# A change to a kernel

A Trainium2 kernel in Tile for eight cores. Each change is traced through the code before it is run; then its result is given, and at the end why.

## The inputs

From the reference program:

~~~python
D_MODEL = 1024
BATCH = 1
SEQ = 512
DEPTH = 2
CHUNK = 64
Q_BLOCK = 128
CONV_K = 4
EPS = 1e-6
GLA_HEADS = 4
GLA_DK = 64
GLA_DV = 128
GLA_QK = GLA_HEADS * GLA_DK
GLA_WIDTH = GLA_HEADS * GLA_DV
GLA_GATE_RANK = 16
GLA_GATE_TEMP = 16.0
DIFF_HEADS = 4
DIFF_DH = 64
DIFF_DV = 2 * DIFF_DH
DIFF_QK = DIFF_HEADS * 2 * DIFF_DH
DIFF_WIDTH = DIFF_HEADS * DIFF_DV
MIX_WIDTH = GLA_WIDTH + DIFF_WIDTH
GLA_CONV_WIDTH = 2 * GLA_QK + GLA_WIDTH
SPLIT_SIZES = (GLA_QK, GLA_QK, GLA_WIDTH, GLA_GATE_RANK, GLA_WIDTH,
               DIFF_QK, DIFF_QK, DIFF_WIDTH, DIFF_WIDTH)
IN_WIDTH = 2 * GLA_QK + 2 * GLA_WIDTH + GLA_GATE_RANK + 2 * DIFF_QK + 2 * DIFF_WIDTH
DEPTH_2 = 1
CHUNK_2 = 128
A_WIDTH = D_MODEL
A_HEADS = 8
A_HEAD_DIM = A_WIDTH // A_HEADS
B_WIDTH = D_MODEL
B_GROUPS = 16
B_GROUP_DIM = B_WIDTH // B_GROUPS
CONV_WIDTH = 3
D_FF = ((8 * D_MODEL // 3 + 127) // 128) * 128
N_IN = 2 * A_WIDTH + 3 * B_WIDTH + 2 * D_MODEL
_drawn_inputs = setup_float32
def setup_float32(seed=0):
    out = dict(first_inputs(seed))
    for name, value in second_inputs(seed + 1).items():
        if name != "x":
            out[name + "_2"] = value
    return out
def setup_float32(seed=0):
    import zlib
    import numpy as np
    out = dict(_drawn_inputs(seed))
    spreads = {}
    factors = {'norm_g': 7.128,
     'w_gk': 3.165,
     'b_gk': 8.0,
     'gla_norm_g': 8.0,
     'qn_g': 8.0,
     'kn_g': 8.0,
     'lam_q1': 5.909,
     'lam_k1': 4.574,
     'lam_q2': 4.798,
     'lam_k2': 6.183,
     'diff_norm_g': 8.0,
     'sgu_norm_2': 200.0,
     'sgu_b_2': 200.0,
     'ffn2_norm_2': 83.912,
     'ffn1_norm_2': 8.0,
     'ffn1_w_in_2': 2.867,
     'ffn1_w_out_2': 2.875,
     'mix_norm_2': 5.925}
    for name, (base, spread) in spreads.items():
        noise = np.random.default_rng([zlib.crc32(name.encode()), seed]).standard_normal(out[name].shape)
        drawn = base * np.exp(spread * noise) if base else spread * noise
        out[name] = __import__('jax').numpy.asarray(drawn.astype(out[name].dtype))
    for name, factor in factors.items():
        out[name] = (out[name] * factor).astype(out[name].dtype)
    return out
def setup_inputs():
    return {k: jnp.asarray(v).astype(jnp.bfloat16) for k, v in setup_float32(0).items()}
~~~

## The kernel

This version passes the check below. Parts that the changes do not touch are left out, as marked.

~~~python
import math
import concourse.bass as bass
from concourse import mybir
from concourse.masks import make_identity
AF = mybir.ActivationFunctionType
ALU = mybir.AluOpType
AX = mybir.AxisListType
F32, BF, F16 = mybir.dt.float32, mybir.dt.bfloat16, mybir.dt.float16
G8 = [list(range(8))]
ALL = ("core_a", "core_b", "hbm")
T = 512
SC1 = 1.0 / 16.0
H = 256
# ... lines 14 to 35 left out
class Ev:
    def __init__(self):
        self.t = None
class Sched:
    def __init__(self, slots, w=0.12, wp=0.12):
        self.free = {}
        self.w, self.wp = w, wp
        self.slots = {k: [0.0] * n for k, n in slots.items()}
# ... lines 44 to 49 left out
    def step(self, c, t):
        try:
            c[4] = c[2].send(None if c[4] is None else t)
            c[3] = t
            self.chains.append(c)
        except StopIteration:
            pass
    def pick(self, chains):
        best = None
        for c in chains:
            op = c[4]
            t = c[3]
            if isinstance(op, Ev):
                if op.t is None:
# ... lines 64 to 77 left out
            if best is None or c2[:3] < best[:3]:
                best = c2
        return best
    def run(self, stop=None, until=None):
        drain = False
        while self.chains:
            best = None
            if drain or (stop is not None and stop.t is not None):
# ... lines 86 to 89 left out
            if best is None:
                best = self.pick(self.chains)
            assert best is not None, "no chain can go on"
            c = best[3]
            if until is not None and not drain and len(best) == 5 and best[4] > until:
# ... lines 95 to 98 left out
            if isinstance(op, Ev) or len(op) == 2:
# ... lines 100 to 108 left out
                self.slots[a].append(end + 0.2)
            c[5] += len(acq) - len(rel)
            self.step(c, end + 0.2)
def O(eng, dur, fn, acq=None, rel=None):
    return (eng, dur, fn, acq or "", rel or "")
def kernel(tc, ins, outs):
    nc = tc.nc
    out = outs[0]
    PE, ACT, DVE, POOL, SP = nc.tensor, nc.scalar, nc.vector, nc.gpsimd, nc.sync
    ET = mybir.EngineType
    SET_LE = "natural_log_exp_and_others"
    with tc.sbuf_pool(name="sb", bufs=1) as pool, tc.psum_pool(name="ps", bufs=1) as pp, tc.manual_schedule(
        engines={ET.Activation, ET.SP, ET.PE, ET.DVE, ET.Pool}
    ):
        uid = [0]
        def sb(shape, dt=F32, tag=None, bufs=1):
            uid[0] += 1
            nm = f"{tag or 't'}_{uid[0]}"
            return pool.tile(shape, dt, name=nm, tag=tag or nm, bufs=bufs)
        def tmpf(tag, shape=(128, H), dt=F32, bufs=2):
            return sb(list(shape), dt, tag=tag, bufs=bufs)
        def psA(shape=(128, 512), dt=F32):
            uid[0] += 1
            return pp.tile(list(shape), dt, name=f"pa{uid[0]}", tag="A", bufs=5)
        def psB(shape=(128, 512), dt=F32):
            uid[0] += 1
            return pp.tile(list(shape), dt, name=f"pb{uid[0]}", tag="B", bufs=3)
        def hsl(h):
            return slice(H * h, H * h + H)
        GA = "R p f -> S p R f"
        GR = "R p f -> S (R p) f"
        A2A = "R p S f -> S p R f"
        def xchg(*items):
            with tc.collective(replica_groups=G8, shared_outs=[o for o, _, _ in items], sems=len(items)) as cc:
                incs = []
                for n, (o, i, kind) in enumerate(items):
                    kw = dict(rearrange=kind) if kind == A2A else dict(repeat=kind)
                    incs.append(cc.remote_dma_broadcast_einops(o, i, remote_sem=cc.sems[n], **kw))
                for n, (o, _, _) in enumerate(items):
                    cc.wait_inc(cc.sems[n], incs[n], acquire=[o])
        x_tok = sb([128, 4, 1024], BF, tag="xtok")
        def load_x(c):
            SP.dma_start(
                out=x_tok[:, 2 * c : 2 * c + 2, :],
                in_=ins["x"][0, 256 * c : 256 * c + 256, :].rearrange("(c p) d -> p c d", p=128),
            )
        rowsC = sb([8, 128], BF)
# ... lines 156 to 169 left out
        win = [sb([128, 8, 512], BF, tag=f"W{i}") for i in range(2)]
# ... lines 171 to 232 left out
        def sigm(dst, src, scale=-1.0):
            ACT.activation(dst, src, AF.Exp, scale=scale)
            ACT.activation(dst, dst, AF.Ln, bias=1.0)
            ACT.activation(dst, dst, AF.Exp, scale=-1.0)
# ... lines 237 to 244 left out
        def xtr(g, k2s):
            for k2 in k2s:
                pX = psA([128, 2, H], BF)
# ... lines 248 to 259 left out
                if k2 % 2:
                    ACT.activation(sdst, dst, AF.Square)
# ... lines 262 to 292 left out
        def c_ada(lj):
            for l, j in lj:
# ... lines 295 to 299 left out
                yield O("PE", 0.45, mm, "B")
                yield O("DVE", 0.07, lambda: DVE.tensor_copy(adat[:], pm[0][:]), None, "B")
# ... lines 302 to 327 left out
                    yield O("DVE", 0.07, lambda: DVE.tensor_copy(sh16[:, l : l + 1], mod[:, l, 0:1]))
# ... lines 329 to 392 left out
        def c_par_gla(ev):
            yield O("DVE", 0.14, lambda: DVE.tensor_scalar(nwgk[:], wgk[:], -1.0, None, op0=ALU.mult))
            yield O("DVE", 0.07, lambda: DVE.tensor_scalar(nbgk[:], colB[:, 24:26], -1.0, None, op0=ALU.mult))
            def dg(l, j):
# ... lines 397 to 402 left out
                return O(
                    "ACT",
                    0.3,
                    lambda: ACT.activation(diag[:, l, j, :], id16[:], AF.Copy, scale=colB[:, 8 * l + j : 8 * l + j + 1]),
# ... lines 407 to 410 left out
            yield O("DVE", 0.07, lambda: DVE.tensor_scalar(gcol8[:], colB[:, 16:18], 0.125, None, op0=ALU.mult))
        def c_par_gla2():
            for j in range(8):
                yield O(
                    "ACT", 0.3, lambda: ACT.activation(diag[:, 1, j, :], id16[:], AF.Copy, scale=colB[:, 8 + j : 9 + j])
# ... lines 416 to 430 left out
        def c_par_diff2(ev):
# ... lines 432 to 448 left out
            yield O("PE", 0.3, mm, "B")
            yield O("ACT", 0.2, lambda: ACT.activation(lexp[:], pL[0][:], AF.Exp), None, "B")
# ... lines 451 to 472 left out
        def scale_hi(t):
            cs = slice(128 * t, 128 * t + 128)
            for k in range(8):
                if t == 2:
                    ACT.activation(whi[:, k, cs], win[0][:, k, cs], AF.Copy, scale=gsall[:, k, :])
# ... lines 478 to 496 left out
        for t in range(2):
            cs = slice(128 * t, 128 * t + 128)
            p = psA()
# ... lines 500 to 506 left out
            if t == 0:
# ... lines 508 to 510 left out
                ACT.activation(ln0[:], pss0[:], AF.Ln, scale=1.0 / 1024.0, bias=cst[:, 2:3])
                rB = sb([128, T], F32, tag="rB0")
                ACT.activation(rB[:], ln0[:], AF.Exp, scale=-0.5)
# ... lines 514 to 519 left out
                    shall[0][:, k, :],
                    start=(k == 0),
                    stop=(k == 7),
                )
        params()
        DVE.tensor_copy(bias[:], bias_ps[:])
        def late0(S, evt):
            for t in range(2):
                evt[t][0].t = evt[t][1].t = 0.0
            def one(t):
                p = [None]
                for q in range(4):
                    def mm():
                        if q == 0:
                            p[0] = psA()
                        for k in (2 * q, 2 * q + 1):
                            PE.matmul(
                                p[0][:],
                                whi[:, k, 128 * t : 128 * t + 128],
                                xall[:, k, :],
# ... lines 540 to 546 stand in the diff
                yield from c_ada([(0, 2), (1, 1), (1, 0), (1, 2)])
            def xt():
                p = [None]
                def mm():
                    p[0] = psB([128, 512], BF)
                    for c in range(4):
                        PE.transpose(p[0][:, 128 * c : 128 * c + 128], xo[:, c, :], idb[:])
                yield O("PE", 0.45, mm, "B")
                yield O("ACT", 0.6, lambda: ACT.activation(xT0[:], p[0][:], AF.Copy), None, "B")
            S.add(0, one(2))
            S.add(4, one(3))
            S.add(2, misc(), 5.5)
            S.add(2, xt(), 9.0)
        def c_sigm(buf, prio=0):
            yield O("ACT", 0.52, lambda: ACT.activation(buf, buf, AF.Exp, scale=-1.0))
            yield O("ACT", 0.52, lambda: ACT.activation(buf, buf, AF.Ln, bias=1.0))
            yield O("ACT", 0.52, lambda: ACT.activation(buf, buf, AF.Exp, scale=-1.0))
# ... lines 564 to 570 stand in the diff
                PE.matmul(p[0][:], ones_b[:], sq[:], start=True, stop=True)
            yield O("PE", 0.2, mm, "B")
            yield evz
            yield O("DVE", 0.4, lambda: DVE.scalar_tensor_tensor(zsg[:], zt, zbias, zs, op0=ALU.add, op1=ALU.mult))
# ... lines 575 to 583 stand in the diff
                0.36,
                lambda: ACT.activation(ln[:], p[0][:], AF.Ln, scale=1.0 / 128.0, bias=cst[:, 2:3]),
                None,
                "B",
            )
            yield O("ACT", 0.31, lambda: ACT.activation(ln[:], ln[:], AF.Exp, scale=-0.5))
            t = yield O("DVE", 0.34, lambda: DVE.tensor_tensor(og, ln[:], zsg[:], op=ALU.mult))
            evdone.t = t
        Sst = sb([64, 8, 128], F32, tag="wlo")
        qk0 = sb([128, 2, 2, T], F16, tag="dqk0")
        qk1 = sb([128, 2, T], F16, tag="dqk1")
        vTs = sb([128, 4, 128], F16, tag="dvT")
        zsA = sb([128, T], F32, tag="zs")
        qvA = sb([128, 2, T], F16, tag="gqv2")
        kvA = sb([128, 4, 192], F16, tag="gkv")
        avA = sb([128, 8], F32, tag="gav")
        prT = sb([128, 4, 2, T], F16, tag="xtok")
        prA = [[prT[:, i, m] for m in range(2)] for i in range(4)]
        smA = sb([128, 4, 2], F32, tag="dsm")
        nmA = sb([128, 4, 2], F32, tag="dnm")
        def arm_tiles(l):
            d = {}
            for n in ("w2", "w3", "w4", "w5"):
                d[n] = sb([128, T], F32, tag=n)
            d["gsg"] = sb([128, 2, T], F32, tag="gsg")
            d["gkd"] = sb([128, T], F16, tag="gkd")
            d["gl"] = sb([16, T], F16, tag="gl")
            d["s16"] = [sb([64, 4, 128], F16, tag="gS16", bufs=2) for _ in range(2)]
            d["rc"] = [sb([128, 2], F32, tag="drc", bufs=2) for _ in range(2)]
# ... lines 613 to 618 stand in the diff
            yield O("ACT", 0.52, lambda: ACT.activation(buf, buf, AF.Exp, scale=-1.0))
            yield O("ACT", 0.52, lambda: ACT.activation(buf, buf, AF.Ln, bias=1.0))
            yield O("ACT", 0.52, lambda: ACT.activation(buf, buf, AF.Exp, scale=-1.0))
        def c_z(h, tmp, bias, evt, evz):
            z = zsA[:, hsl(h)]
            yield evt
            yield O(
                "DVE",
                0.25,
                lambda: DVE.tensor_scalar(z, tmp[3][:, hsl(h)], bias[:, 3:4], -44.0, op0=ALU.add, op1=ALU.max),
            )
            yield O("ACT", 0.31, lambda: ACT.activation(z, z, AF.Exp, scale=-1.0))
# ... lines 631 to 643 stand in the diff
                yield O(
                    "DVE", 0.2, lambda: DVE.tensor_scalar(gl[:, hs_], tmp[2][0:16, hs_], bias[0:16, 2:3], None, op0=ALU.add)
                )
                py = [None]
                def mm():
                    py[0] = psA([128, H])
                    PE.matmul(py[0][:], nwgk[:, l, :], gl[:, hs_], start=True, stop=True)
                yield O("PE", 0.2, mm, "A")
                yield O(
                    "DVE",
                    0.38,
                    lambda: DVE.tensor_scalar(y[:, hs_], py[0][:], nbgk[:, l : l + 1], 40.0, op0=ALU.add, op1=ALU.min),
                )
                yield O("ACT", 0.31, lambda: ACT.activation(y[:, hs_], y[:, hs_], AF.Exp))
                yield O("ACT", 0.31, lambda: ACT.activation(y[:, hs_], y[:, hs_], AF.Ln, bias=1.0))
                yield O(
                    "DVE",
                    0.38,
                    lambda: DVE.scalar_tensor_tensor(
                        sp[:, hs_], py[0][:], nbgk[:, l : l + 1], y[:, hs_], op0=ALU.add, op1=ALU.max
                    ),
                    None,
                    "A",
# ... lines 667 to 679 left out
                evdf[h].t = yield O(
                    "ACT", 0.31, lambda: ACT.activation(df[64:128, hs_], df[64:128, hs_], AF.Exp, scale=1.0 / 16.0)
                )
                yield O(
                    "ACT", 0.1, lambda: ACT.activation(avA[0:64, n4], cs3[0:64, n4, 63], AF.Exp, scale=-1.0 / 16.0)
                )
            def g_conv(h):
# ... lines 687 to 699 left out
                def mm():
                    p[0] = psA([128, 2, H])
# ... lines 702 to 710 left out
                yield O("PE", 1.2, mm, "A")
                s = sg[:, h, :].rearrange("p (t c) -> p t c", t=2)
                yield O("DVE", 0.6, lambda: DVE.tensor_scalar(s, p[0][:], -44.0, None, op0=ALU.max))
                yield from c_sigm(sg[:, h, :])
                evc[h].t = yield O(
                    "DVE", 0.6, lambda: DVE.tensor_tensor(qvA[:, :, hs_], p[0][:], s, op=ALU.mult), None, "A"
                )
            def g_kv(h):
# ... lines 719 to 733 left out
                        k0 = H * h + 128 * c
                        PE.transpose(pT[0][:, c, 0:64], kd[64:128, k0 : k0 + 128], id16[64:128, 64:128])
                yield O("PE", 0.45, tr, "B")
                evkv[h].t = yield O(
                    "DVE", 0.28, lambda: DVE.tensor_copy(kvA[:, 2 * h : 2 * h + 2, :], pT[0][:]), None, "B"
                )
            def g_states(h):
                yield evkv[h]
                if h:
                    yield evs[0][3]
                pu = []
                def um():
                    for _ in range(2):
                        pu.append(psB([64, 2, 128]))
                    for n in range(4):
                        c, s = 2 * h + n // 2, (n % 2) * 64
                        PE.matmul(
                            pu[n % 2][:, n // 2, :],
                            kvA[s : s + 64, c, 0:64],
                            kvA[s : s + 64, c, 64:192],
# ... lines 754 to 761 stand in the diff
                    g = 4 * h + n
                    yield O("ACT", 0.2, lambda: ACT.activation(S16[:, n, :], Sst[:, g, :], AF.Copy))
                    t = yield O(
                        "PE",
                        0.1,
                        lambda: PE.matmul(
                            po[h][0][:, 64 * n : 64 * n + 64],
                            S16[:, n, :],
                            qvA[0:64, 0, 64 * g : 64 * g + 64],
                            start=True,
                            stop=True,
                        ),
                    )
                    if n == 3:
                        evo[h].t = t
                for n in range(4):
                    S.add(1 + 6 * h, rd(n))
                for n in range(4):
                    g = 4 * h + n
                    def upd():
# ... lines 782 to 788 left out
                    evs[h][n].t = yield O("DVE", 0.26, upd, None, "BB" if n == 3 else None)
            evs = [[Ev() for _ in range(4)] for _ in range(2)]
            ctx = dict(evt=evt, evd=evd)
            stop = stages[0](S, ctx)
            evpar = Ev()
# ... lines 794 to 798 left out
            for h in range(2):
# ... lines 800 to 804 left out
                S.add(1 + 6 * h, g_states(h))
                S.add(
                    1 + 6 * h,
                    c_tail(
                        po[h],
                        tmp[3][:, hs_],
                        bias[:, 3:4],
                        zsA[:, hs_],
                        gcol8[:, l : l + 1],
                        0.125,
                        og[h][:],
                        evo[h],
                        evz[h],
                        evd[h],
                        tl["ts"][h],
                    ),
                )
            S.run(stop)
            yield
            for st in stages[1:]:
# ... lines 825 to 835 stand in the diff
                yield evgq
                if h == 0:
                    yield O("DVE", 0.07, lambda: DVE.tensor_tensor(b2[:], bias[:, 0:1], gqk[:, l : l + 1], op=ALU.mult))
                evq2[h].t = yield O(
                    "DVE",
                    0.25,
                    lambda: DVE.tensor_scalar(
                        t2[:, hs_], tmp[0][:, hs_], gqk[:, l : l + 1], b2[:], op0=ALU.mult, op1=ALU.add
                    ),
                )
            def g_norm(h):
                hs_ = hsl(h)
                sq = tl[("w2", "w3")[h]][:]
                if l:
                    sq = sq.bitcast(BF)[:, 0:T]
                rr = tl[("w4", "w5")[h]]
                rr3 = rr[:].rearrange("p (t c) -> p t c", t=2)
                yield evt[0][h]
                yield evt[1][h]
                for t in range(2):
                    yield O(
                        "ACT",
                        0.36,
                        lambda: ACT.activation(
                            sq[:, H * t : H * t + H], tmp[t][:, hs_], AF.Square, bias=bias[:, t : t + 1]
                        ),
                    )
                p = [None]
# ... lines 864 to 870 stand in the diff
                    lambda: ACT.activation(rr[:], p[0][:], AF.Ln, scale=1.0 / 64.0, bias=cst[:, 2:3]),
                    None,
                    "B",
                )
                yield O("ACT", 0.52, lambda: ACT.activation(rr[:], rr[:], AF.Exp, scale=-0.5))
                yield evq2[h]
                dst = qk1[:, :, hs_] if l else rr3
                yield O("DVE", 0.36, lambda: DVE.tensor_tensor(dst[:, 0, :], t2[:, hs_], rr3[:, 0, :], op=ALU.mult))
                e = yield O(
                    "DVE",
                    0.36,
                    lambda: DVE.scalar_tensor_tensor(
                        dst[:, 1, :], tmp[1][:, hs_], bias[:, 1:2], rr3[:, 1, :], op0=ALU.add, op1=ALU.mult
                    ),
                )
                if l == 0:
                    yield O("ACT", 0.55, lambda: ACT.activation(qk0[:, 0, :, hs_], rr3, AF.Copy))
                    e = yield O(
                        "DVE",
                        0.6,
# ... lines 891 to 893 left out
            def g_v(h):
# ... lines 895 to 897 left out
                    "DVE", 0.25, lambda: DVE.tensor_scalar(v16[:, hs_], tmp[2][:, hs_], bias[:, 2:3], None, op0=ALU.add)
# ... lines 899 to 904 left out
                yield O("PE", 0.25, tr, "B")
                evv[h].t = yield O(
                    "DVE", 0.2, lambda: DVE.tensor_copy(vTs[:, 2 * h : 2 * h + 2, :], pT[0][:]), None, "B"
                )
            def g_scores(i, m, evp):
# ... lines 910 to 918 left out
                def mm():
                    ps[0] = psA()
# ... lines 921 to 926 left out
                yield O("PE", (0.00085 * 3 if l == 0 else 0.00085) * n + 0.2, mm, "A")
                yield O(
                    "DVE",
                    0.08 + n / 980.0,
                    lambda: DVE.tensor_reduce(
                        nmA[:, i, m : m + 1], ps[0][:, 0:n], axis=AX.X, op=ALU.max, negate=True
                    ),
                )
                evp.t = yield O(
                    "ACT",
                    0.25 + n / 1200.0,
                    lambda: ACT.activation(
                        prA[i][m][:, 0:n],
                        ps[0][:, 0:n],
                        AF.Exp,
                        bias=nmA[:, i, m : m + 1],
                        accum_out=smA[:, i, m : m + 1],
                    ),
                    None,
                    "A",
                )
            cnt = [[], []]
# ... lines 949 to 956 stand in the diff
                yield O("DVE", 0.08, lambda: DVE.reciprocal(rc[:], smA[:, i, :]))
                yield O(
                    "DVE", 0.08, lambda: DVE.tensor_tensor(rc[:, 1:2], rc[:, 1:2], nlam[:, l : l + 1], op=ALU.mult)
                )
                def dd():
                    for m in range(2):
                        DVE.tensor_scalar(D[:, m, :], id16[:], rc[:, m : m + 1], None, op0=ALU.mult)
                yield O("DVE", 0.33, dd)
                pa = [None]
                def mm():
                    pa[0] = psB([128, 4, 128])
                    for j in range(i + 1):
                        for m in range(2):
                            PE.matmul(
                                pa[0][:, j, :],
                                prA[i][m][:, 128 * j : 128 * j + 128],
                                D[:, m, :],
                                start=(m == 0),
                                stop=(m == 1),
                            )
                yield O("PE", 0.22 * (i + 1), mm, "B")
                yield O(
                    "DVE",
                    0.07 + 0.133 * (i + 1),
                    lambda: DVE.tensor_copy(aT[:, 0 : i + 1, :], pa[0][:, 0 : i + 1, :]),
                    None,
                    "B",
                )
                ic = 128 * (i - 2 * h)
# ... lines 986 to 993 stand in the diff
                cnt[h].append(t)
                if len(cnt[h]) == 2:
# ... lines 996 to 1002 stand in the diff
                    zsA[:, hs_],
                    zg[:, l : l + 1],
                    1.0,
                    og[h][:],
                    evo[h],
                    evz[h],
# ... lines 1009 to 1023 stand in the diff
            evgq, evnl = Ev(), Ev()
            if l == 0:
                S.add(0, c_par_diff(evgq))
                S.add(3, c_par_diff2(evnl))
            else:
                evgq.t = evnl.t = 0.0
            for h in range(2):
                S.add(0 + 6 * h, g_q2(h))
                S.add(0 + 6 * h, g_norm(h))
                S.add(3 + 6 * h, g_v(h))
                S.add(5 + 4 * h, c_z(h, tmp, bias, evt[3][h], evz[h]))
                for i in (2 * h, 2 * h + 1):
                    for m in range(2):
                        S.add(1 + 6 * h, g_scores(i, m, evp[i][m]))
                    S.add(1 + 6 * h, g_av(i, evp[i]))
                S.add(0 + 6 * h, tail(h))
            S.run(stop)
            yield
            for st in stages[1:]:
                S.run(st(S, ctx))
                yield
        def make_arms(l, tmp, bias, stages):
            og = [sb([128, H], F16, tag="og", bufs=2) for _ in range(2)]
            tl = arm_tiles(l)
            g = gla(l, tmp, bias, og, stages, tl)
            d = diff(l, tmp, bias, og, stages, tl)
# ... lines 1050 to 1084 left out
        def c_send(h, x32, gcol, D, prio, extra=()):
            xs = tmpf("xs", dt=F16)
            D["evx"], D["evs"] = Ev(), Ev()
            yield O("DVE", 0.26, lambda: DVE.tensor_scalar(xs[:], x32[:], gcol, None, op0=ALU.mult))
            sq = tmpf("sqx", dt=BF)
            r = sb([1, H], F32, tag="ssr", bufs=2)
            def ssq():
                p = [None]
                def mm():
                    p[0] = psB([1, H])
                    PE.matmul(p[0][:], ones_b[:, 0:1], sq[:], start=True, stop=True)
                yield O("PE", 0.15, mm, "B")
                yield O("ACT", 0.33, lambda: ACT.activation(r[:], p[0][:], AF.Copy), None, "B")
            yield O("ACT", 0.31, lambda: ACT.activation(sq[:], x32[:], AF.Square))
# ... lines 1099 to 1105 left out
        def c_norm(D, sc, epscol):
            D["evr"] = Ev()
# ... lines 1108 to 1112 left out
            yield O("PE", 0.43, mm, "B")
            r = tmpf("rB", bufs=3)
            D["rb"] = r
            yield O(
                "ACT",
                0.36,
                lambda: ACT.activation(
                    r[:], p[0][:], AF.Ln, scale=sc * sc / 1024.0, bias=cst[:, epscol : epscol + 1]
                ),
                None,
                "B",
            )
            D["evr"].t = yield O("ACT", 0.31, lambda: ACT.activation(r[:], r[:], AF.Exp, scale=-0.5))
        def c_wout(l, h, oa, xold, gcol, X, D, sc, epscol, prio):
            p = [None]
            def mm():
                p[0] = psA([128, H])
                for k in range(8):
                    PE.matmul(p[0][:], wo[l][:, k, :], oa[:, k, :], start=(k == 0), stop=(k == 7))
            yield O("PE", 0.9, mm, "A")
            xn = tmpf("xT", bufs=4)
            X[h] = xn
            yield O(
# ... lines 1136 to 1139 left out
                "A",
            )
            extra = ((shall[1][:], sh16[:, 1:2], GA),) if l == 0 and h == 0 else ()
            yield from c_send(h, xn, gcol, D, prio, extra)
# ... lines 1144 to 1146 left out
        def send_ops(l, oa, xold, gcol, xn, bufs, e):
            xs, sq, r = bufs
            p = [None]
            for q in range(2):
                def mm():
                    if q == 0:
                        p[0] = psA([128, H])
                    for k in range(4 * q, 4 * q + 4):
                        PE.matmul(p[0][:], wo[l][:, k, :], oa[:, k, :], start=(k == 0), stop=(k == 7))
                yield O("PE", 0.6, mm, "A" if q == 0 else None)
            yield O(
# ... lines 1158 to 1161 left out
                "A",
            )
            yield O("ACT", 0.31, lambda: ACT.activation(sq[:], xn[:], AF.Square))
            yield O("DVE", 0.26, lambda: DVE.tensor_scalar(xs[:], xn[:], gcol, None, op0=ALU.mult))
            p2 = [None]
            def mm2():
                p2[0] = psB([1, H])
                PE.matmul(p2[0][:], ones_b[:, 0:1], sq[:], start=True, stop=True)
            yield O("PE", 0.15, mm2, "B")
            e.t = yield O("ACT", 0.33, lambda: ACT.activation(r[:], p2[0][:], AF.Copy), None, "B")
        def send_bufs():
            return tmpf("xs", dt=F16), tmpf("sqx", dt=BF), sb([1, H], F32, tag="ssr", bufs=2)
        def send(D, bufs, *extra):
            xs, _, r = bufs
            D["hs"] = new_hs()
            D["ss"] = sb([8, H], F32, tag="ssall", bufs=2)
            xchg((D["hs"][:], xs[:], GA), (D["ss"][:], r[:], GR), *extra)
            D["evx"] = Ev()
            D["evx"].t = 0.0
# ... lines 1181 to 1185 left out
        def embed(key, prio, wait, *args):
            def st(S, ctx):
                e = ctx[key] = Ev()
# ... lines 1189 to 1194 left out
        def st0a(S, ctx):
            late0(S, ctx["evt"])
            return ctx["evd"][0]
        def to_end(S, ctx):
            return None
        def after_a(ctx):
            return ctx["evd"][0].t + 2.4
# ... lines 1202 to 1211 left out
        send(D1[0], V["bufs"], (shall[1][:], sh16[:, 1:2], GA))
# ... lines 1213 to 1225 left out
        def project(S, ctx, h, prio, t0):
            evr = Ev()
            if h == 0:
                ctx["evb"] = Ev()
            def norm():
# ... lines 1231 to 1234 left out
                yield O("PE", 0.43, mm, "B")
                r = rb1[h]
                yield O(
                    "ACT",
                    0.36,
                    lambda: ACT.activation(
                        r[:], p[0][:], AF.Ln, scale=SC1 * SC1 / 1024.0, bias=cst[:, 0:1]
                    ),
                    None,
                    "B",
                )
                evr.t = yield O("ACT", 0.31, lambda: ACT.activation(r[:], r[:], AF.Exp, scale=-0.5))
            def bias_():
# ... lines 1248 to 1259 left out
                yield O("PE", 1.2, mm, "B")
                ctx["evb"].t = yield O("DVE", 0.07, lambda: DVE.tensor_copy(bias1[:], bp[0][:]), None, "B")
            def proj(t2):
                p = [None]
                for u in range(2):
                    for q in range(2):
                        def mm():
                            if u == 0 and q == 0:
                                p[0] = psA([128, 2, H])
# ... lines 1269 to 1277 left out
                        yield O("PE", 0.7, mm, "A" if u == 0 and q == 0 else None)
                yield evr
                for u in range(2):
                    e = yield O(
# ... lines 1282 to 1287 left out
                        "A" if u == 1 else None,
# ... lines 1289 to 1297 left out
        def st1b(S, ctx):
            project(S, ctx, 1, 4, ctx["b"].t + 2.8)
            return ctx["evd"][0]
# ... lines 1301 to 1314 left out
        send(D1[1], V["bufs"])
# ... lines 1316 to 1330 left out
        V["bufs"] = send_bufs()
        part()
        send(DN[0][0], V["bufs"])
        part()
        oB = gather(og[1])
        pW = psB([128, 128], BF)
        PE.transpose(pW[:], ws_q[:], idb[:])
        wsT = sb([128, 128], BF)
        DVE.tensor_copy(wsT[:], pW[:])
        pG = psB([128, 128])
        PE.matmul(pG[:], ones_b[0:1, :], gsgu[:], start=True, stop=True)
        gB = sb([128, 128], F32)
        DVE.tensor_copy(gB[:], pG[:])
        pC2 = psB([128, 4], BF)
        PE.transpose(pC2[:, 0:3], cw2[:], idb[0:3, 0:3])
        colC = sb([128, 4], F32)
        DVE.tensor_copy(colC[:, 0:3], pC2[:, 0:3])
        diag2 = sb([128, 3, 128], BF)
        for j in range(3):
            DVE.tensor_scalar(diag2[:, j, :], idb[:], colC[:, j : j + 1], None, op0=ALU.mult)
        tpad = sb([128, T + 2], BF)
        DVE.memset(tpad[:, 0:1], 0.0)
        DVE.memset(tpad[:, T + 1 : T + 2], 0.0)
        S = Sched({"A": 5, "B": 3, "Z": 4, "W": 2}, 0.15, 0.75)
        sizes = [128, 128, 96]
        def wait_key(d, key):
            yield (d, key)
        def c_ffn(i, h, Xo, Xn, Din, after):
            yield from wait_key(Din, "evx")
            yield Din["evx"]
            if len(hids) <= i:
                ffn_bufs()
            hid = hids[i][:, h]
            evh = [Ev() for _ in range(3)]
            def tailt(t, p):
                m = sizes[t]
                yield from wait_key(Din, "evr")
                yield Din["evr"]
                rb = Din["rb"]
                gu1 = sb([128, 2, H], F32, tag="mz", bufs=4)
                yield O(
                    "DVE",
                    0.6,
                    lambda: DVE.tensor_tensor(
                        gu1[0:m], p[0][0:m], rb[0:m, :].unsqueeze(1).to_broadcast([m, 2, H]), op=ALU.mult
                    ),
                    "ZW",
                    "A",
                )
                c = tmpf("w0")
                yield O("DVE", 0.2, lambda: DVE.tensor_scalar(c[0:m, :], gu1[0:m, 0, :], -44.0, None, op0=ALU.max))
                w = tmpf("w1")
                evw = Ev()
# ... lines 1384 to 1390 left out
                for sc, bias_, fn in ((-1.0, None, AF.Exp), (1.0, 1.0, AF.Ln), (-1.0, None, AF.Exp)):
                    yield O(
                        "ACT",
                        0.31,
                        lambda: ACT.activation(c[0:m, :], c[0:m, :], fn, scale=sc, **({"bias": 1.0} if bias_ else {})),
# ... lines 1396 to 1398 left out
                    "DVE", 0.34, lambda: DVE.tensor_tensor(hid[0:m, t, :], w[0:m, :], c[0:m, :], op=ALU.mult), None, "ZW"
                )
            for t in range(3):
                m = sizes[t]
                p = [None]
                def mm():
                    p[0] = psA([128, 2, H])
# ... lines 1406 to 1415 left out
                yield O("PE", 2.0, mm, "A")
# ... lines 1417 to 1420 left out
            evp = [Ev() for _ in range(4)]
            def evac(s2, p):
                dst = part[:, 2 * s2 : 2 * s2 + 2, :]
                if s2 % 2:
                    evp[s2].t = yield O("ACT", 0.48, lambda: ACT.activation(dst, p[0][:], AF.Copy), None, "A")
                else:
                    evp[s2].t = yield O("DVE", 0.6, lambda: DVE.tensor_copy(dst, p[0][:]), None, "A")
            for s2 in range(4):
                p = [None]
                def mm():
                    p[0] = psA([128, 2, H])
                    for u in range(2):
                        s = 2 * s2 + u
                        for t in range(3):
                            m = sizes[t]
                            PE.matmul(
                                p[0][:, u, :],
                                fw2[i][0:m, t, 128 * s : 128 * s + 128],
                                hid[0:m, t, :],
                                start=(t == 0),
                                stop=(t == 2),
                            )
                yield O("PE", 0.78, mm, "A")
                S.add(2 * h, evac(s2, p), S.free["PE"])
            for e in evp:
                yield e
            red = ios[i][1][:, h]
            yield O("X", 2.4, lambda: xchg((red[:], part[:], A2A)))
            p = [None]
            def idm():
                p[0] = psA([128, H])
                for s in range(8):
                    PE.matmul(p[0][:], idb[:], red[:, s, :], start=(s == 0), stop=(s == 7))
            yield O("PE", 1.05, idm, "A")
            xn = tmpf("xT", bufs=4)
            Xn[h] = xn
            yield O(
                "DVE",
                0.4,
                lambda: DVE.scalar_tensor_tensor(xn[:], p[0][:], 0.5, Xo[h][:], op0=ALU.mult, op1=ALU.add),
                None,
                "A",
            )
            yield from after(h, xn)
        def send_after(gcol, Dn):
            def f(h, xn):
                yield from c_send(h, xn, gcol, Dn[h], h)
                yield from c_norm(Dn[h], SC2, 1)
            return f
        hids, ios = [], []
        def ffn_bufs():
            hids.append(sb([128, 2, 3, H], BF, tag="Vb"))
            ios.append((sb([128, 2, 8, H], BF, tag="xtok"), sb([128, 2, 8, H], BF, tag="hsq")))
        mgt = sb([128, 2, 2, H], F32, tag="W0")
        S.add(0, c_norm(DN[0][0], SC2, 1))
        S.add(
            2, then_norm(c_wout(1, 1, oB, X[1][:], g2[:, 0:1], XN[0], DN[0][1], SC2, 1, 1), DN[0][1], SC2, 1), 2.0
        )
        for h in range(2):
            S.add(2 * h, c_ffn(0, h, XN[0], XN[1], DN[0][h], send_after(g2[:, 1:2], DN[1])), 3.0 * h)
        M = [dict(evt=Ev(), evya=Ev(), evyb=Ev(), evb=Ev(), evg=Ev()) for _ in range(2)]
        def bc2(t):
            return t[:].unsqueeze(1).to_broadcast([128, 2, H])
        def c_mixer(h):
            Din, m_ = DN[1][h], M[h]
            yield from wait_key(Din, "evx")
            yield Din["evx"]
            def pair(js, out):
                def mm():
                    out.append(psA([128, len(js), H]))
# ... lines 1491 to 1495 left out
                return O("PE", 1.02 * len(js), mm, "A")
            def t_vu(p):
# ... lines 1498 to 1500 left out
                yield O(
                    "DVE", 0.6, lambda: DVE.tensor_tensor(z[:], p[0][:], bc2(Din["rb"]), op=ALU.mult), "Z", "A"
                )
                q = sb([128, 2, H], F32, tag=f"w{2+h}")
                yield O("ACT", 0.52, lambda: ACT.activation(q[:], z[:], AF.Square))
# ... lines 1506 to 1510 left out
                yield O("DVE", 0.34, lambda: DVE.tensor_scalar(q[:], q[:], -44.0 / GS, None, op0=ALU.max))
                yield O("ACT", 0.52, lambda: ACT.activation(q[:], q[:], AF.Exp, scale=-GS))
                yield O("ACT", 0.52, lambda: ACT.activation(q[:], q[:], AF.Ln, bias=1.0))
                yield O("ACT", 0.52, lambda: ACT.activation(q[:], q[:], AF.Exp, scale=-1.0))
                vu = sb([128, 2, H], F16, tag="gqv", bufs=2)
                yield O("DVE", 0.6, lambda: DVE.tensor_tensor(vu[:], z[:], q[:], op=ALU.mult), None, "Z")
# ... lines 1517 to 1521 left out
                yield O("PE", 0.15, tr, "B")
                vT = sb([128, 2, 128], F16, tag="vT2", bufs=2)
                yield O("DVE", 0.2, lambda: DVE.tensor_copy(vT[:], pv[0][:]), None, "B")
                ssv = sb([128, 2], F32, tag="ssv", bufs=2)
                junk = sb([128, 128], F32, tag="junk")
                def sqs():
                    for c in range(2):
                        ACT.activation(junk[:], vT[:, c, :], AF.Square, accum_out=ssv[:, c : c + 1])
# ... lines 1530 to 1538 left out
                yield O(
                    "ACT", 0.1, lambda: ACT.activation(s[:], s[:], AF.Ln, scale=1.0 / 1024.0, bias=cst[:, 2:3])
                )
                yield O("ACT", 0.1, lambda: ACT.activation(s[:], s[:], AF.Exp, scale=-0.5))
# ... lines 1543 to 1556 left out
                yield O("PE", 0.25, sg, "B")
                ya = tmpf("ya", dt=BF)
                m_["evya"].t = yield O(
                    "DVE", 0.34, lambda: DVE.tensor_tensor(ya[:], pm[0][:], vu[:, 1, :], op=ALU.mult), None, "B"
                )
                m_["ya"] = ya
            def t_cx(p):
# ... lines 1564 to 1568 left out
                yield O("DVE", 0.34, lambda: DVE.tensor_tensor(c[:], p[0][:, 0, :], rb[:], op=ALU.mult), "W")
                yield O("DVE", 0.34, lambda: DVE.tensor_tensor(t[:], p[0][:, 1, :], rb[:], op=ALU.mult), None, "A")
                m_["evt"].t = yield O(
# ... lines 1572 to 1575 left out
                    "W",
                )
            def t_b(p):
# ... lines 1579 to 1582 left out
                m_["evb"].t = yield O(
                    "DVE", 0.34, lambda: DVE.tensor_tensor(b[:], p[0][:, 0, :], Din["rb"][:], op=ALU.mult), None, "A"
                )
            def t_g(p):
# ... lines 1587 to 1590 left out
                yield O(
                    "DVE", 0.6, lambda: DVE.tensor_tensor(g[:], p[0][:], bc2(Din["rb"]), op=ALU.mult), None, "A"
                )
                yield O("DVE", 0.34, lambda: DVE.tensor_scalar(g[:], g[:], -44.0, None, op0=ALU.max))
# ... lines 1595 to 1603 left out
        def c_conv(h):
# ... lines 1605 to 1615 left out
            yield O("PE", 0.35, mm, "B")
            yb = tmpf("yb", dt=BF)
            m_["yb"] = yb
            m_["evyb"].t = yield O(
                "DVE", 0.34, lambda: DVE.tensor_tensor(yb[:], p[0][:], m_["b"][:], op=ALU.mult), None, "B"
            )
        def c_merge(h):
# ... lines 1623 to 1631 left out
            def mm():
                p[0] = psA([128, 2, H])
# ... lines 1634 to 1636 left out
            yield O("PE", 2.05, mm, "A")
            yield m_["evg"]
            mm_ = sb([128, 2, H], F32, tag="mz", bufs=4)
            yield O("DVE", 0.6, lambda: DVE.tensor_tensor(mm_[:], p[0][:], m_["g"][:], op=ALU.mult), "Z", "A")
            mg = tmpf("mgx", dt=BF)
            yield O("DVE", 0.34, lambda: DVE.tensor_tensor(mg[:], mm_[:, 0, :], mm_[:, 1, :], op=ALU.add), None, "Z")
# ... lines 1643 to 1646 left out
            def mo():
                p[0] = psA([128, H])
                for k in range(8):
                    PE.matmul(p[0][:], wpr[2][:, k, :], g["m"][:, k, :], start=(k == 0), stop=(k == 7))
            yield O("PE", 1.05, mo, "A")
            xn = tmpf("xT", bufs=4)
            XN[2][h] = xn
            yield O("DVE", 0.34, lambda: DVE.tensor_tensor(xn[:], p[0][:], XN[1][h][:], op=ALU.add), None, "A")
# ... lines 1655 to 1669 left out
        def fin(h, xf):
            sq = tmpf("sqx", dt=BF)
            gx = tmpf("ya", dt=BF)
            yield O("DVE", 0.2, lambda: DVE.tensor_scalar(gx[:], xf[:], colB[:, 37:38], None, op0=ALU.mult))
            yield O("ACT", 0.31, lambda: ACT.activation(sq[:], xf[:], AF.Square))
# ... lines 1675 to 1679 left out
            def m2():
                p["s"] = psB([128, 2])
                for c in range(2):
                    PE.matmul(
                        p["s"][:, c : c + 1], sq[:, 128 * c : 128 * c + 128], ones_b[:, 0:1], start=True, stop=True
                    )
            yield O("PE", 0.15, mm, "B")
            yield O("PE", 0.1, m2, "B")
            pay = tmpf("yb", dt=BF)
            yield O("DVE", 0.2, lambda: DVE.tensor_copy(pay[:], p["f"][:]), None, "B")
            fp = sb([128, 2], F32, tag="ssv", bufs=2)
            yield O("DVE", 0.07, lambda: DVE.tensor_copy(fp[:], p["s"][:]), None, "B")
# ... lines 1692 to 1702 left out
            yield O("ACT", 0.1, lambda: ACT.activation(s[:], s[:], AF.Ln, scale=1.0 / 1024.0, bias=cst[:, 2:3]))
            yield O("ACT", 0.1, lambda: ACT.activation(s[:], s[:], AF.Exp, scale=-0.5))
            oo = sb([128, 2, 8, 128], BF, tag=("wlo", "gsg")[h])
            def st(c):
                def f():
# ... lines 1708 to 1711 left out
                    else:
                        ACT.activation(oo[:, c], src, AF.Copy, scale=s[:, c : c + 1])
# ... lines 1714 to 1720 left out
~~~

## The check

Each version is built for the chip and then run in the instruction-level simulator with its race detector on. The run must end, and the outputs must be finite and agree with the reference within bounds. A version can fail by a data race, a semaphore race, a deadlock, NaN or inf, wrong values, a read of memory that it has not written, or a refusal by the build. The simulator fills memory that was never written with NaN and refuses most reads of bytes that still belong to an earlier tile. Tile gives a tile its slot at its first write; tiles of one tag take their slots in the order in which the code first writes them, while other ready work may be reordered; a deadlock over slots is found when the kernel is built.

## Change 1, to the kernel above

~~~diff
--- before.py
+++ after.py
@@ -540,7 +540,7 @@
                                 start=(k == 0),
                                 stop=(k == 7),
                             )
-                    yield O("PE", 0.48, mm, "A" if q == 0 else None)
+                    yield O("PE", 0.53, mm, "A" if q == 0 else None)
                 e = yield O("DVE", 0.6, lambda: DVE.tensor_tensor(tmp[t][:], p[0][:], rB[:], op=ALU.mult), None, "A")
                 evt[t][0].t = evt[t][1].t = e
             def misc():
@@ -564,7 +564,7 @@
         def c_tail(po, zt, zbias, zs, gcol, osc, og, evo, evz, evdone, ts):
             sq, zsg, ln = ts
             yield evo
-            yield O("ACT", 0.3, lambda: ACT.activation(sq[:], po[0][:], AF.Square, scale=osc))
+            yield O("ACT", 0.3, lambda: ACT.activation(sq[:], po[0], AF.Square, scale=osc))
             p = [None]
             def mm():
                 p[0] = psB([128, H])
@@ -575,9 +575,7 @@
             yield O(
                 "DVE",
                 0.4,
-                lambda: DVE.scalar_tensor_tensor(zsg[:], po[0][:], gcol, zsg[:], op0=ALU.mult, op1=ALU.mult),
-                None,
-                "A",
+                lambda: DVE.scalar_tensor_tensor(zsg[:], po[0], gcol, zsg[:], op0=ALU.mult, op1=ALU.mult),
             )
             yield O(
                 "ACT",
@@ -613,6 +611,8 @@
             d["D"] = [sb([128, 2, 128], F16, tag="dD", bufs=2) for _ in range(2)]
             d["aT"] = [sb([128, 4, 128], F16, tag="daT", bufs=2) for _ in range(2)]
             d["ts"] = [(tmpf("sq", dt=BF), tmpf("w0"), tmpf("w1")) for _ in range(2)]
+            d["po"] = psA([128, 2, H])
+            DVE.memset(d["po"][0:1, 0, 0:1], 0.0)
             d["b2"] = sb([128, 1], F32, tag="db2")
             return d
         def c_sigm(buf):
@@ -631,13 +631,13 @@
             yield O("ACT", 0.31, lambda: ACT.activation(z, z, AF.Ln, bias=1.0))
             evz.t = yield O("ACT", 0.31, lambda: ACT.activation(z, z, AF.Exp, scale=-1.0))
         def gla(l, tmp, bias, og, stages, tl):
-            S = Sched({"A": 5, "B": 3})
+            S = Sched({"A": 4, "B": 3}, 0.05, 0.05)
             evt = [[Ev(), Ev()] for _ in range(4)]
             evc, evdf, evkv, evo, evz, evd = [[Ev(), Ev()] for _ in range(6)]
             y, sp, cs, df, sg, kd, gl = (tl[n] for n in ("w2", "w3", "w4", "w5", "gsg", "gkd", "gl"))
             cs3 = cs[:].rearrange("p (n c) -> p n c", c=64)
             df3 = df[:].rearrange("p (n c) -> p n c", c=64)
-            po = [[None], [None]]
+            po = [[tl["po"][:, h, :]] for h in range(2)]
             def g_gate(h):
                 hs_, n4 = hsl(h), slice(4 * h, 4 * h + 4)
                 yield evt[2][h]
@@ -754,8 +754,7 @@
                             start=True,
                             stop=True,
                         )
-                    po[h][0] = psA([128, H])
-                yield O("PE", 0.4, um, "ABB")
+                yield O("PE", 0.4, um, "BB")
                 S16 = tl["s16"][h]
                 def rd(n):
                     yield evs[h][n]
@@ -825,11 +824,11 @@
                 S.run(st(S, ctx))
                 yield
         def diff(l, tmp, bias, og, stages, tl):
-            S = Sched({"A": 4, "B": 3})
+            S = Sched({"A": 4, "B": 3}, 0.05, 0.05)
             evt = [[Ev(), Ev()] for _ in range(4)]
             evq2, evqk, evv, evz, evo, evd = [[Ev(), Ev()] for _ in range(6)]
             b2, t2, v16 = tl["b2"], tl["gsg"][:, 0, :], tl["gkd"]
-            po = [[None], [None]]
+            po = [[tl["po"][:, h, :]] for h in range(2)]
             def g_q2(h):
                 hs_ = hsl(h)
                 yield evt[0][h]
@@ -864,7 +863,7 @@
                 def mm():
                     p[0] = psB()
                     PE.matmul(p[0][:], (blk if l else blkf)[:], sq, start=True, stop=True)
-                yield O("PE", 0.43 if l else 1.05, mm, "B")
+                yield O("PE", 0.43 if l else 1.7, mm, "B")
                 yield O(
                     "ACT",
                     0.57,
@@ -949,8 +948,6 @@
             def g_av(i, evp):
                 h = i // 2
                 rc, D, aT = tl["rc"][i % 2], tl["D"][i % 2], tl["aT"][i % 2]
-                if h:
-                    yield evd[0]
                 yield evp[0]
                 yield evp[1]
                 yield evnl
@@ -986,8 +983,6 @@
                 for hh in range(h + 1):
                     yield evv[hh]
                 def av():
-                    if po[h][0] is None:
-                        po[h][0] = psA([128, H])
                     for j in range(i + 1):
                         PE.matmul(po[h][0][:, ic : ic + 128], vTs[:, j, :], aT[:, j, :], start=(j == 0), stop=(j == i))
                 t = yield O("PE", 0.11 * (i + 1), av)
@@ -996,7 +991,7 @@
                     evo[h].t = max(cnt[h])
             def tail(h):
                 hs_ = hsl(h)
-                g = c_tail(
+                return c_tail(
                     po[h],
                     tmp[3][:, hs_],
                     bias[:, 3:4],
@@ -1009,15 +1004,6 @@
                     evd[h],
                     tl["ts"][h],
                 )
-                v = None
-                while True:
-                    try:
-                        op = g.send(v)
-                    except StopIteration:
-                        return
-                    if not isinstance(op, Ev) and "A" in op[4]:
-                        op = op[:4] + (op[4].replace("A", ""),)
-                    v = yield op
             ctx = dict(evt=evt, evd=evd)
             stop = stages[0](S, ctx)
             evp = [[Ev(), Ev()] for _ in range(4)]
~~~

### Trace

1. Hunks in order.
   - `late0`: only the cost number of an `O("PE", ...)` changes.
   - `c_tail`: `po[0][:]` becomes `po[0]`, and the DVE op loses its release "A".
   - `arm_tiles`: new PSUM tile `psA([128, 2, H])`, tag A, with a one-element DVE memset.
   - `gla`: budget A goes 5 to 4, weights become 0.05, and `po` becomes two views of the new tile. `um` no longer creates `po`, and its acquire goes "ABB" to "BB".
   - `diff`: weights change, `po` becomes views, one cost number changes, `yield evd[0]` is removed from `g_av`, lazy creation is removed from `av`, and `tail` returns `c_tail` directly.

2. Size and shape. H = 256, so [128, 2, 256] fp32 is 2 x 256 x 4 = 2048 bytes per partition, exactly one bank. Tags A (5) and B (3) already fill eight banks, and the tile takes one of the five A slots. View h covers bytes 1024h to 1024h+1023. No space is added. `DVE.memset(d["po"][0:1, 0, 0:1], 0.0)` writes one 4-byte word in PSUM; the Trainium skill's PSUM page permits 4-byte VectorE writes.

3. Names and types. `po[h]` is a one-element list holding `tl["po"][:, h, :]`. `c_tail` receives `po[h]`, so `po[0]` is already the [128, 256] view that ACT and DVE accept. `po[h][0][:, 64 * n : 64 * n + 64]` slices a view further; `t2 = tl["gsg"][:, 0, :]` followed by `t2[:, hs_]` is the same form. `h` is a parameter or fixed local in `g_states` and `g_av`, so no loop variable is captured late.

4. Is every byte written before it is read? In GLA, h = 0: n = 0 writes columns 0..63, n = 1 64..127, n = 3 192..255, all 128 partitions (S16 is [64, 4, 128], so M = 128). `if n == 3: evo[h].t = t` releases the tail. If n = 3 were emitted before n = 2 the read would be short, but `rd(n)` starts with `yield evs[h][n]`, and those are set by one loop in n order. The four rd chains have the same priority and cost, and `evo` depended on n == 3 in the same way before; the changed weights could alter picks among chains. The ready times rise with n: each upd costs 0.26 on DVE, then 0.2 on ACT. ACT and PE are picked among ready rd chains of rising readiness, so inversion would need a tie; the hidden key of `pick` cannot be read, but equal offsets favour the earlier chain. In diff, i = 0 writes ic = 0, i = 1 ic = 128, i = 2 ic = 0, i = 3 ic = 128, and `if len(cnt[h]) == 2` sets evo only after both. Every column is covered.

5. Do the shared bank's written-bits damage a sum? The PSUM page says a starting matmul clears bits over the whole bank and written quadrants, leaving data in place. GLA writes each block with `start=True, stop=True`, so no sum is open. In diff the accumulation over j lies inside one `av()`: for i = 0 one matmul, for i = 2 three, for i = 3 four. These calls are emitted back to back by a single Python function, and PE matmuls complete in program order. No other group can enter between j = 0 and j = i. A later start in the other half clears bits but not the finished data, which ACT and DVE still read intact. The memset word is overwritten by the first starting matmul of view 0.

6. Bank conflict: can PE write half 1 while ACT or DVE reads half 0? Formerly the halves were separate tiles; now `rd` of h = 1 (or `av` for i = 2, no longer behind `evd[0]`) can be emitted around the Square of h = 0. Both views belong to one tile, and Tile orders any two engines on one bank of one tensor, regardless of columns. If av(2) is emitted before the tail of h = 0, the Square waits for it; if after, PE waits for the reads. ACT Square of one half against the DVE `scalar_tensor_tensor` of the other is the same kind of pair, reads included, and gets the same order. All edges run backward in emission order, so they make no cycle.

7. What did `yield evd[0]` protect? Diff's budget was already A:4 with five slots: the fifth was an uncounted `po`, and the second `po` could exist only after the first was finished. With one tile for both halves that reason is gone. The tiles `rc`, `D`, `aT` are indexed i % 2, so i = 2 reuses those of i = 0. Emission earlier is still ordered by Tile's tracking on these tiles, but a generator could interleave: i = 2 might overwrite `aT` before i = 0 has emitted its read. In code order that would be wrong values. For i = 2 to emit the `rc` reciprocal it needs `evp[2][0]` and `evp[2][1]`, from score chains at priority 7 against 1; `g_av(2)` is itself at 7 against 1 for `g_av(0)`. Formerly `evd[0]` closed this firmly; now only priority and timing do. The h = 1 scores also need `evqk[1]`-type events from `g_norm(1)` at priority 6.

8. Follow that interleaving. i = 0 is the shortest: scores with n = 128, then reciprocal 0.08, product 0.08, dd 0.33, PE 0.22, copy about 0.2, then `evv[0]` and av 0.11. i = 2 needs n = 384 scores twice, after the h = 1 normalisation: two Squares at 0.36, a 1.7 PE op for l = 0, Ln, Exp 0.52 and more. Chain i = 0 could be held by `evnl` (priority 3, layer 0) or `evv[0]` (priority 3). `evnl` holds both chains alike, and the one with priority 1 goes first. i = 1 against i = 3 is alike: copy for i = 1 costs 0.336 and the rest is short, while i = 3 needs n = 512 scores. `evv` for i = 2 asks both halves. Overtaking needs a stall of `g_av(0)` of several microseconds; the printed costs give none. Not excluded by a line, but unlikely.

9. Slots. In GLA formerly two `po` came out of five, leaving three for the rest at worst; now four are counted plus one fixed. Releases: `um` acquires "BB" and the last `upd` releases "BB"; `c_tail` keeps only its own "B" pair. The A account balances. Diff's wrapper stripped the "A" release, and now there is none to strip. `po` takes its slot by the memset before the branches, so both branches see one slot. Whether layer 1's `arm_tiles` runs while layer 0's `po` is still live lies in left-out lines; two live ones would leave three against a count of four.

10. The remaining numbers. `Sched({...}, 0.05, 0.05)` matches `w, wp`. Costs 0.53 and 1.7 and the weights affect pick order only; every emission still follows its events.

11. Weighing. No certain fault was found. The riskiest new access is PE writing one half of the `po` bank while the other is read; it is closed by the single tile `d["po"] = psA([128, 2, H])`, which Tile orders per bank. Residual risks are the lost `evd[0]` ordering for `aT`/`D`/`rc` (wrong values) and two `po` live at once (deadlock). The forecast is a pass.

Verdict before the run: it passes the check (chance of passing: 84 in 100).

### Result

The version deadlocked.

~~~text
concourse.bass_interp.DeadlockException: Deadlock detected!
Tile pa214_1104 (needed by I-1101, BassTileConditionalBlock from kernel.py::1037) is waiting for a slot of tag 'A' of pool 'ps' (bufs=5); only 1 of that tag's slots is held (by pa211_1098), but this control-flow block can't start until as many are free as its body uses.
If the tiles on a line above must be live at the same time, raise bufs= for their tag or give some of them another tag.
Core 0, ins I-1291, InstRemoteDMABroadcastHostgenTriggerAnt from kernel.py::142 deadlocked waiting for instruction I-1101, BassTileConditionalBlock from kernel.py::1037 to start in instruction I-1291
Core 0, ins I-1292, InstRegisterAlu from kernel.py::142 deadlocked waiting for instruction I-1291, InstRemoteDMABroadcastHostgenTriggerAnt from kernel.py::142 to start in instruction I-1292
Core 0, ins I-1293, InstRemoteDMABroadcastHostgenTriggerAnt from kernel.py::146 deadlocked waiting for instruction I-1291, InstRemoteDMABroadcastHostgenTriggerAnt from kernel.py::142 to complete in instruction I-1293
Core 0, ins I-1293, InstRemoteDMABroadcastHostgenTriggerAnt from kernel.py::146 deadlocked waiting for instruction I-1174, InstTensorScalarPtr from kernel.py::1151 to complete in instruction I-1293
Core 0, ins I-1293, InstRemoteDMABroadcastHostgenTriggerAnt from kernel.py::146 deadlocked waiting for instruction I-1267, InstTensorScalarPtr from kernel.py::1151 to complete in instruction I-1293
Core 0, ins I-1293, InstRemoteDMABroadcastHostgenTriggerAnt from kernel.py::146 deadlocked waiting for instruction I-1292, InstRegisterAlu from kernel.py::142 to start in instruction I-1293
Core 0, ins I-1294, InstRemoteDMABroadcastHostgenTriggerAnt from kernel.py::146 deadlocked waiting for instruction I-1188, InstActivation from kernel.py::1157 to complete in instruction I-1294
[cut]
~~~

## Trying a fix

Tag A has five slots and one is held, by pa211_1098, yet the block I-1101 cannot start: four free slots are fewer than its body uses. The id 1098 directly before block 1101 makes pa211 likely the `po` of layer 1, which `DVE.memset(d["po"][0:1, 0, 0:1], 0.0)` makes resident before any arm runs. I-1291 waits for the block, and I-1293 waits for I-1291 and for two `xs` writes of `send_ops`, so the block is likely layer 1's first stage, which runs `send_ops` for layer 0's second half before it needs `po`. Why its body counts more than four rests on left-out lines. The added memset set this off; the collectives only wait behind it. One repair is to keep `po` out of its slot until that block is past. The message is cut.

~~~diff
--- before.py
+++ after.py
@@ -600,4 +600,5 @@
         smA = sb([128, 4, 2], F32, tag="dsm")
         nmA = sb([128, 4, 2], F32, tag="dnm")
+        po_tiles = []
         def arm_tiles(l):
             d = {}
@@ -613,5 +614,7 @@
             d["ts"] = [(tmpf("sq", dt=BF), tmpf("w0"), tmpf("w1")) for _ in range(2)]
             d["po"] = psA([128, 2, H])
-            DVE.memset(d["po"][0:1, 0, 0:1], 0.0)
+            po_tiles.append(d["po"])
+            if l == 0:
+                DVE.memset(d["po"][0:1, 0, 0:1], 0.0)
             d["b2"] = sb([128, 1], F32, tag="db2")
             return d
@@ -1299,4 +1302,5 @@
         )
         part()
+        DVE.memset(po_tiles[1][0:1, 0, 0:1], 0.0)
         send(D1[1], V["bufs"])
         gate(wm[0:1, 0, 2, 0:1])
~~~

The tile takes its slot at its first write, so layer 1's first block should find all five A slots free, and the memset still precedes the later arms. Layer 0's blocks started with its own `po` resident. Two risks remain: a later block of layer 1 may also count five slots, and the left-out calls may place `send(D1[1], V["bufs"])` differently from what the message suggests. No bank is added, and no emission order inside the arms changes. Chance of passing: 62 in 100.

The patched version deadlocked.

~~~text
concourse.bass_interp.DeadlockException: Deadlock detected!
Tile pa259_1569 (needed by I-1567, BassTileConditionalBlock from kernel.py::1040) is waiting for a slot of tag 'A' of pool 'ps' (bufs=5); only 1 of that tag's slots is held (by pa211_1098), but this control-flow block can't start until as many are free as its body uses.
If the tiles on a line above must be live at the same time, raise bufs= for their tag or give some of them another tag.
Core 0, ins I-1652, InstRemoteDMABroadcastHostgenTriggerAnt from kernel.py::142 deadlocked waiting for instruction I-1567, BassTileConditionalBlock from kernel.py::1040 to start in instruction I-1652
Core 0, ins I-1653, InstRegisterAlu from kernel.py::142 deadlocked waiting for instruction I-1652, InstRemoteDMABroadcastHostgenTriggerAnt from kernel.py::142 to start in instruction I-1653
[cut]
~~~

### A second try, on top of the first

The run shows the first patch fell short: block I-1101 now starts, and the same refusal meets the later block I-1567, with the same tile pa211_1098 resident. Its 85 numbers up to I-1652 cover both arms, so it is likely the short stage before `send(DN[0][0], V["bufs"])`. The late write only moved the clash: `po` must live across stages, while the blocks' own tiles draw on the same five A slots. Again one slot is held, four are free, and the body counts more. This repair takes `po` out of tag A. PSUM has eight banks, so A drops to four, B keeps three, and `po` gets the last under its own tag. `gla` and `diff` already count A as 4; the last `Sched` counts 5 and must follow.

~~~diff
--- before.py
+++ after.py
@@ -130,5 +130,5 @@
         def psA(shape=(128, 512), dt=F32):
             uid[0] += 1
-            return pp.tile(list(shape), dt, name=f"pa{uid[0]}", tag="A", bufs=5)
+            return pp.tile(list(shape), dt, name=f"pa{uid[0]}", tag="A", bufs=4)
         def psB(shape=(128, 512), dt=F32):
             uid[0] += 1
@@ -613,5 +613,5 @@
             d["aT"] = [sb([128, 4, 128], F16, tag="daT", bufs=2) for _ in range(2)]
             d["ts"] = [(tmpf("sq", dt=BF), tmpf("w0"), tmpf("w1")) for _ in range(2)]
-            d["po"] = psA([128, 2, H])
+            d["po"] = pp.tile([128, 2, H], F32, name=f"po{l}", tag="P", bufs=1)
             po_tiles.append(d["po"])
             if l == 0:
@@ -1342,5 +1342,5 @@
         DVE.memset(tpad[:, 0:1], 0.0)
         DVE.memset(tpad[:, T + 1 : T + 2], 0.0)
-        S = Sched({"A": 5, "B": 3, "Z": 4, "W": 2}, 0.15, 0.75)
+        S = Sched({"A": 4, "B": 3, "Z": 4, "W": 2}, 0.15, 0.75)
         sizes = [128, 128, 96]
         def wait_key(d, key):
~~~

A block can then ask for at most four A slots, and `po` holds none of them. The bank total is 4 + 3 + 1 = 8. Layer 1's `po` takes the P slot after layer 0's last use. The risks are left-out code before the arms that keeps five A tiles live, and a different pick order in the last `Sched`, whose SBUF tiles rotate by tag. Both are open, but the arms' own counts fit. Chance of passing: 66 in 100.

The patched version passed the check.

The run confirms that a separate tag for `po` ends the refusals, and that the code outside the arms fits four A slots. It does not show the layers and stages which both tries guessed from left-out lines; the patched version was not run on a chip. The patch cures the fault. It gives up the fifth A slot everywhere. The last `Sched` count was tested only together with the new tag.

## Why change 1 failed

As the message puts it, this control-flow block can't start until as many slots of tag A are free as its body uses. A slot held across the entry by a tile that the block does not touch is not free. The second run bears this out: moving the first write past one block let it start, and a later block met the same tile. Why a body counts more than four is not printed. Before the change `psA([128, H])` stood inside `um` and `av`, within the arms, so no `po` was held when the first block of its arms was entered; whether one was held at a later entry rests on left-out lines. With `bufs=4` a body can ask for no more than four, and a tile under another tag takes none of them.

On a chip. The build stops while the instructions are being ordered, so no program exists and nothing reaches a chip.

On a chip. The build stops while the instructions are being ordered, so no program exists and nothing reaches a chip.

The trace in hindsight. Step 9 went wrong. It counted "four are counted plus one fixed" and treated slots as granted tile by tile, as the `Sched` budget counts them. It noted that `po` "takes its slot by the memset before the branches", and took that as a reassurance.

Never asked was what a block needs at its entry. `psA` still had `bufs=5`, and `Sched({"A": 4, "B": 3}, 0.05, 0.05)` only shapes emission order; it reserves nothing with Tile.

Step 9's other worry, two `po` live in different layers, is not what was reported: one A slot was held. Step 11 ties the deadlock risk to that and names the shared bank as the riskiest access, while a single `po` was enough. The overtaking of `aT`, `D` and `rc` left open in steps 7 and 8 remains in the patched version, which also lacks `yield evd[0]`; its run did not show that fault.

To carry over. When a change moves a tile's first write from inside a conditional block to before it, add the slots held across the entry of every block in the tile's life that does not use the tile to the slots of that tag the body may use, and compare with `bufs`; a budget kept in the kernel's own scheduler does not bound that count. Moving the write past one block helps only if no later block in the tile's life that does not use the tile asks for more slots than are then free.
